# A change to a kernel

A Trainium2 kernel in Tile. Each change is traced through the code before it is run; then its result is given, and at the end why.

## The inputs

From the reference program:

~~~python
D_MODEL = 1024
BATCH = 1
SEQ = 2048
DEPTH = 1
DEC_BATCH = 1
DEC_SEQ = 64
PAST_LEN = 2048
CHUNK = 64
HEAD_DIM = 64
N_HEADS = 8
N_KV_HEADS = 2
GROUP = N_HEADS // N_KV_HEADS
ATTN_WIDTH = N_HEADS * HEAD_DIM
KV_WIDTH = N_KV_HEADS * HEAD_DIM
WINDOW = 128
WIN_CACHE = min(WINDOW, PAST_LEN)
ROPE_THETA = 10000.0
RET_HEADS = 4
RET_HEAD_DIM = 128
RET_WIDTH = RET_HEADS * RET_HEAD_DIM
RET_THETA = 10000.0
MIX_WIDTH = ATTN_WIDTH + RET_WIDTH
D_FF = 4 * D_MODEL
EPS = 1e-6
SPLITS = [ATTN_WIDTH,
          ATTN_WIDTH + KV_WIDTH,
          ATTN_WIDTH + 2 * KV_WIDTH,
          ATTN_WIDTH + 2 * KV_WIDTH + RET_WIDTH,
          ATTN_WIDTH + 2 * KV_WIDTH + 2 * RET_WIDTH,
          ATTN_WIDTH + 2 * KV_WIDTH + 3 * RET_WIDTH]
IN_WIDTH = ATTN_WIDTH + 2 * KV_WIDTH + 4 * RET_WIDTH
kernel_name = 'hymba_swa_sink_retention_stream_step'
_drawn_inputs = setup_inputs
def setup_inputs(seed: int = 0) -> dict:
    key = jax.random.key(seed)
    ks = jax.random.split(key, 16)
    f32 = jnp.float32
    x_prompt = jax.random.normal(ks[0], (BATCH, SEQ, D_MODEL), f32)
    x_sample = jax.random.normal(ks[1], (DEC_BATCH, DEC_SEQ, D_MODEL), f32)
    cache_k = jax.random.normal(ks[2], (DEPTH, DEC_BATCH, WIN_CACHE, N_KV_HEADS, HEAD_DIM), f32)
    cache_v = jax.random.normal(ks[3], (DEPTH, DEC_BATCH, WIN_CACHE, N_KV_HEADS, HEAD_DIM), f32)
    state_ret = jax.random.normal(ks[4], (DEPTH, DEC_BATCH, RET_HEADS, RET_HEAD_DIM, RET_HEAD_DIM), f32)
    norm1 = 1.0 + 0.05 * jax.random.normal(ks[5], (DEPTH, D_MODEL), f32)
    w_in = jax.random.normal(ks[6], (DEPTH, D_MODEL, IN_WIDTH), f32) * D_MODEL ** -0.5
    sinks = 0.5 * jax.random.normal(ks[7], (DEPTH, N_HEADS), f32)
    w_out = jax.random.normal(ks[8], (DEPTH, MIX_WIDTH, D_MODEL), f32) * MIX_WIDTH ** -0.5
    norm2 = 1.0 + 0.05 * jax.random.normal(ks[9], (DEPTH, D_MODEL), f32)
    w_up = jax.random.normal(ks[10], (DEPTH, D_MODEL, D_FF), f32) * D_MODEL ** -0.5
    w_down = jax.random.normal(ks[11], (DEPTH, D_FF, D_MODEL), f32) * D_FF ** -0.5
    norm_f = 1.0 + 0.05 * jax.random.normal(ks[12], (D_MODEL,), f32)
    return {'x_prompt': x_prompt, 'x_sample': x_sample, 'cache_k': cache_k, 'cache_v': cache_v,
            'state_ret': state_ret, 'norm1': norm1, 'w_in': w_in, 'sinks': sinks, 'w_out': w_out,
            'norm2': norm2, 'w_up': w_up, 'w_down': w_down, 'norm_f': norm_f}
def setup_inputs(seed=0):
    import zlib
    import numpy as np
    out = dict(_drawn_inputs(seed))
    spreads = {}
    factors = {'sinks': 64.0}
    for name, (base, spread) in spreads.items():
        noise = np.random.default_rng([zlib.crc32(name.encode()), seed]).standard_normal(out[name].shape)
        drawn = base * np.exp(spread * noise) if base else spread * noise
        out[name] = __import__('jax').numpy.asarray(drawn.astype(out[name].dtype))
    for name, factor in factors.items():
        out[name] = (out[name] * factor).astype(out[name].dtype)
    return out
~~~

## The kernel

This version passes the check below. Parts that the changes do not touch are left out, as marked.

~~~python
import math
from contextlib import ExitStack
import numpy as np
import concourse.bass as bass
import concourse.tile as tile
from concourse import mybir
from concourse.masks import make_identity
from concourse._compat import with_exitstack
F32 = mybir.dt.float32
F32R = mybir.dt.float32r
AF = mybir.ActivationFunctionType
ALU = mybir.AluOpType
AX = mybir.AxisListType
PS = bass.MemoryType.PSUM
DR = bass.MemoryType.DRAM
D = 1024
FF = 4096
SEQ = 2048
DEC = 64
NTOK = SEQ + DEC
NT = SEQ // 128 + 1
EPS = 1e-6
CN = (384, 512, 512)
C0 = (0, 384, 896)
WP = sum(CN)
NB = 352
NBLK = NTOK // NB
NP = 3
PN = 2 * NB
ORDER = (1, 6, 5, 7, 2, 4, 3)
_LOG_G = np.log1p(-np.exp2(np.float32(-5.0) - np.arange(4, dtype=np.float32))).astype(np.float32)
@with_exitstack
def body(ctx, tc, xt, xd, xtok, w1, wout, wup, wdn, gains, sinks, ck, cv, sret, rot, rdec, qdec, dmask,
         yT, nkp, nvp, nrp, nks, nvs, nrs):
    nc = tc.nc
    NK = D // 128
    cp = ctx.enter_context(tc.tile_pool(name="const", bufs=1))
    dp = ctx.enter_context(tc.tile_pool(name="scratch", bufs=1, space=DR))
    late, early, order = ExitStack(), ExitStack(), ExitStack()
    mscr = dp.tile([8, 128, NTOK], F32, name="mscr")
    hscr = dp.tile([NK, 128, NTOK], F32, name="hscr")
    ascr = dp.tile([NP, 7, 128, 4, NB], F32, name="ascr")
    vscr = dp.tile([NP, 7, 128, 16, NB], F32, name="vscr")
    uscr = dp.tile([4, 128, 16, 512], F32, name="uscr")
    sscr = dp.tile([4, 4, 128, 2048], F32, name="sscr")
    idf = cp.tile([128, 128], F32, name="idf")
    make_identity(nc, idf)
    idr = cp.tile([128, 128], F32R, name="idr")
    nc.vector.tensor_copy(idr, idf)
    ones = cp.tile([128, 128], F32R, name="ones")
    nc.vector.tensor_scalar(ones, idf, 0.0, 1.0, op0=ALU.mult, op1=ALU.add)
    gsb = cp.tile([128, 3, NK], F32, name="gsb")
    sk = cp.tile([128, 2, 4], F32, name="sk")
    nsk = cp.tile([128, 2, 4], F32, name="nsk")
    mhalf = cp.tile([128, 3], F32, name="mhalf")
    nc.gpsimd.memset(mhalf, -0.5)
    ss = cp.tile([128, NT], F32, name="ss")
    rs = cp.tile([128, NT], F32, name="rs")
    hrs = cp.tile([128, NT], F32, name="hrs")
    rsv = cp.tile([128, NT, 4], F32, name="rsv")
    def pool(**kw):
        return tc.tile_pool(reuse_waits="tile", **kw)
    qp = ctx.enter_context(tc.tile_pool(name="qp", bufs=8))
    quads = [0]
    def quad(name, dt=F32R, tag=None):
        quads[0] += 1
        return qp.tile([128, 4, NB], dt, name=name, tag=tag or "qab"[1 + (quads[0] - 1) // 8 % 2])
    def split_scaled(t, x, g):
        nc.scalar.activation(t[:, 0], x, AF.Copy, scale=g)
        nc.vector.scalar_tensor_tensor(t[:, 1], x, g, t[:, 0].bitcast(F32), op0=ALU.mult, op1=ALU.subtract)
    k1 = late.enter_context(tc.tile_pool(name="k1", bufs=1))
    wk = late.enter_context(tc.tile_pool(name="wk", bufs=1))
    wB = early.enter_context(tc.tile_pool(name="wB", bufs=8, side="right"))
    xp = early.enter_context(tc.tile_pool(name="xp", bufs=2, side="right"))
    zp = ctx.enter_context(tc.tile_pool(name="zp", bufs=3, space=PS))
    pp = ctx.enter_context(tc.tile_pool(name="pp", bufs=5, space=PS))
    tabs = {}
    last_pool = [None]
    def load_tables(ph):
        h = slice(2 * ph, 2 * ph + 2)
        eng = nc.gpsimd if ph else nc.sync
        qd = k1.tile([128, 2, 128], F32, name="qd")
        dm = k1.tile([128, 2, 128], F32, name="dm")
        dms = k1.tile([64, 2, 64], F32, name="dms")
        eng.dma_start(qd, qdec[:, h])
        eng.dma_start(dm, dmask[:, h])
        eng.dma_start(dms, dmask[0:64, 4 + 2 * ph:6 + 2 * ph, 0:64])
        tabs[ph] = qd, dm, dms
    rd = k1.tile([128, 2, 4], F32, name="rd")
    def load_w(ph, c, k, spare=False, tag=None):
        n = CN[c]
        x = qp.tile([128, 4, NB], F32, name="wraw", tag="b").rearrange("p a n -> p (a n)") if spare else \
            wk.tile([128, 2, 384 if tag == "p" else 256], F32, name="waraw", tag=tag).rearrange("p a n -> p (a n)") if tag else \
            xp.tile([128, 512], F32, name="raw", bufs=6)
        nc.sync.dma_start(x[:, :n], w1[ph, :, k, C0[c]:C0[c] + n])
        return x[:, :n]
    def weights(ph, c, raws=(), ks=range(NK)):
        out = []
        n = CN[c]
        for k in ks:
            x = raws[k]
            s = wB.tile([128, 2, n], F32R, name=f"w1_{ph}_{c}_{k}", tag="c0") if c == 0 else \
                quad(f"w1_{ph}_{c}_{k}", tag="qab"[c]).rearrange("p a n -> p (a n)")[:, :1024].rearrange("p (a n) -> p a n", a=2)
            split_scaled(s, x, gsb[:, 0, k:k + 1])
            out.append(s)
        return out
    def tok(t):
        return t * 128, (128 if t < NT - 1 else DEC)
    def load_x(t, first=False, tag="xr"):
        t0, T = tok(t)
        xr = xp.tile([128, NK, 128], F32, name="xr", tag=tag, bufs=1)
        if T < 128:
            xr = xr.rearrange("p k t -> p (k t)")[:, :NK * T].rearrange("p (k t) -> p k t", k=NK)
        if not first:
            nc.sync.dma_start(xr, xt[:, :, t0:t0 + T] if T == 128 else xd)
        return xr
    def split_x(t, xr, first=False):
        t0, T = tok(t)
        xh = xp.tile([128, NK, 128], F32R, name="xh")
        xl = xp.tile([128, NK, 128], F32R, name="xl") if T == 128 else None
        for a in (slice(0, 4), slice(4, 8)) if first else (slice(0, 8),):
            h = xh[:, a, :T]
            l = xl[:, a, :] if T == 128 else xh[:, a, 64:128]
            nc.scalar.activation(h, xr[:, a, :T], AF.Copy)
            (nc.vector if first else nc.gpsimd).tensor_sub(l, xr[:, a, :T], h.bitcast(F32))
        return xh, xl
    def load_aux(ph, t, tag="xk"):
        t0, T = tok(t)
        rt = xp.tile([128, 384], F32, name="rt")
        if ph == 0:
            xk = xp.tile([128, D], F32, name="xk", tag=tag, bufs=1)
            nc.sync.dma_start(xk[:T], xtok[t0:t0 + T])
            squares[t] = xk
        nc.sync.dma_start(rt[:T], rot[t0:t0 + T])
        return rt
    squares = {}
    last_act, last_dve = [None], [None]
    def token_norm(t):
        t0, T = tok(t)
        xk = squares.pop(t)
        with tc.issue_after(last_act[0].ins) if last_act[0] is not None else ExitStack():
            nc.scalar.activation(xk[:T], xk[:T], AF.Square, accum_out=ss[:T, t:t + 1])
            ms = means[t] = xp.tile([128, 1], F32, name="ms")
            nc.gpsimd.tensor_scalar(ms[:T], ss[:T, t:t + 1], 1.0 / D, EPS, op0=ALU.mult, op1=ALU.add)
            nc.gpsimd.tensor_tensor(rs[:T, t:t + 1], ms[:T], mhalf[:T, 0:1], op=ALU.pow)
    means = {}
    def token_rest(t):
        t0, T = tok(t)
        ms = means.pop(t)
        nc.gpsimd.tensor_scalar(hrs[:T, t:t + 1], rs[:T, t:t + 1], 0.5, None, op0=ALU.mult)
        nc.gpsimd.tensor_scalar(ss[:T, t:t + 1], ms[:T], 4.0 / 128, None, op0=ALU.mult)
        nc.gpsimd.tensor_scalar(rsv[:T, t, :], rd[:T, 0 if T == 128 else 1, :], rs[:T, t:t + 1], None, op0=ALU.mult)
    def xprep(n):
        if n not in xraw:
            xraw[n] = load_x(tiles[n][1])
        return list(split_x(tiles[n][1], xraw[n]))
    def psum(name, dt=F32):
        return pp.tile([128, 512], dt, name=name, tag="w")
    def rotate(dst, z, T, t, nb, hd, cs):
        h = hd // 2
        r = rs[:T, t:t + 1]
        t1 = wk.tile([128, 512], F32, name="rot1", tag="rot1", bufs=2)[:T, :nb * hd].rearrange(
            "p (b d) -> p b d", d=hd)
        t2 = wk.tile([128, 512], F32, name="rot2", tag="rot2", bufs=2)[:T, :nb * hd].rearrange(
            "p (b d) -> p b d", d=hd)
        c, s = cs[:, 0], cs[:, 1]
        def bc(a, w):
            return a.unsqueeze(1).broadcast_to([T, nb, w])
# ... lines 169 to 172 left out
    def new_kw():
        return wk.tile([128, 2, 256], F32R, name="kw", bufs=2)
    def new_hl():
        return wk.tile([128, 128], F32R, name="hl", bufs=3)
    def keys(xs):
        for x, o in xs:
            for d in (o[0:64, 0], o[64:128, 1]):
                nc.scalar.activation(d, x, AF.Copy)
        yield
        for x, o in xs:
            for d in (o[0:64, 1], o[64:128, 0]):
                nc.vector.tensor_sub(d, x, o[0:64, 0].bitcast(F32))
        yield
    class Att:
        pass
    def att_a(c, ph, t, z0, rt, kw, kw_next, hl_prev):
        t0, T = tok(t)
        c.ph, c.t, c.t0, c.T, c.kw, c.kw_next, c.hl_prev, c.nch = ph, t, t0, T, kw, kw_next, hl_prev, T // 64
        zr = c.zr = wk.tile([128, 6, 64], F32, name="zr", bufs=2)
# ... lines 192 to 196 left out
        vd = c.vd = wk.tile([128, 2, 128], F32R, name="vd", bufs=3)
# ... lines 198 to 212 left out
    def att_b(c):
# ... lines 214 to 224 left out
        qT = c.qT = wk.tile([128, 2, 4, 64], F32R, name="qT")
        xs, parts = [], []
        for h in range(2):
            a, b = slice(64 * h, 64 * h + 64), slice(64 - 64 * h, 128 - 64 * h)
            xs.append(pq[a, 0:256].rearrange("p (j c q) -> p j c q", j=2, q=64)[:, :, :nch])
            parts.append([qT[r, :nch, h::2].rearrange("p c j q -> p j c q") for r in (a, b)])
            nc.scalar.activation(parts[h][0], xs[h], AF.Copy)
        next(k)
        for x, (qh, ql) in zip(xs, parts):
            nc.vector.tensor_sub(ql, x, qh.bitcast(F32))
        if c.kw_next is not None:
            nc.vector.tensor_copy(c.kw_next[:, :, 0:128], c.kw[:, :, 128:256].bitcast(F32))
    def att_c(a):
        t, g, kw, qT, nch = a.t, a.ph, a.kw, a.qT, a.nch
        p = a.p = wk.tile([128, 2, 384], F32, name="p")
        mx = wk.tile([128, 4], F32, name="mx")
        ngm = wk.tile([128, 4], F32, name="ngm")
        sm = wk.tile([128, 4], F32, name="sm")
        es = wk.tile([128, 4], F32, name="es")
# ... lines 244 to 278 left out
    def att_d(a):
# ... lines 280 to 283 left out
        K = 128 if n == 2 and t > 0 else 64
# ... lines 285 to 291 left out
        th = wk.tile([128, 512], F32R, name="ph")
        tl = wk.tile([128, 512], F32R, name="pl")
        tm = wk.tile([128, 2, 256], F32R, name="pm")
# ... lines 295 to 305 left out
    def att_e(a):
# ... lines 307 to 309 left out
        for c in range(nch):
            for i, (l, r) in enumerate(a.parts[c]):
                nc.tensor.matmul(po[:, 256 * c:256 * c + 256], l, r, start=i == 0, stop=i == len(a.parts[c]) - 1)
        ob = wk.tile([64, 512], F32, name="ob")
        nc.scalar.activation(ob[:, :nu * 128], po[64:128, :nu * 128], AF.Copy)
        mix = wk.tile([128, 2, 2, 64], F32, name="mix", bufs=2)
        def view(x, h):
            return x[:64, :nu * 128].rearrange("d (c p h q) -> d h p c q", p=2, h=2, q=64)[:, h]
# ... lines 318 to 321 left out
    def ret_a(c, ph, t, z1, rt):
        t0, T = tok(t)
        c.rt0, c.rT, c.rt_, c.h0 = t0, T, t, 2 * ph
        cs = rt[:T, 128:384].rearrange("p (a d) -> p a d", a=2)
        qk = c.qk = wk.tile([128, 4, 128], F32, name="qk", bufs=2)
        rotate(qk[:T], z1[:T].rearrange("p (b d) -> p b d", d=128), T, t, 4, 128, cs)
    def ret_v(c, z2):
        t, T, h0 = c.rt_, c.rT, c.h0
        vs = c.vs = wk.tile([128, 2, 128], F32, name="vs")
        for h in range(2):
            nc.scalar.activation(vs[:T, h], z2[:T, h * 128:h * 128 + 128], AF.Copy,
                                 scale=rsv[:T, t, h0 + h:h0 + h + 1])
        gz = z2[:T, 256:512]
        sig = wk.tile([128, 256], F32, name="sig")
        last_act[0] = nc.scalar.activation(sig[:T], gz, AF.Tanh, scale=hrs[:T, t:t + 1])
        c.sil = sig
        nc.vector.scalar_tensor_tensor(sig[:T], sig[:T], 1.0, gz, op0=ALU.add, op1=ALU.mult)
    def ret_b(c):
        T, h0, qk = c.rT, c.h0, c.qk
        pt = psum("ptr")
        for b in range(4):
            nc.tensor.transpose(pt[:, b * 128:b * 128 + T], qk[:T, b], idf[:T, :T])
        pv = pt.rearrange("p (b n) -> p b n", b=4)[:, :, :T]
        c.rqT = wk.tile([128, 2, 128], F32, name="rqT")
        c.rkT = wk.tile([128, 2, 128], F32, name="rkT")
        nc.vector.tensor_mul(c.rqT[:, :, :T], pv[:, 0:2], tabs[c.ph][0][:, :, :T])
        nc.scalar.activation(c.rkT[:, :, :T], pv[:, 2:4], AF.Copy)
    def ret_c(c):
        T, h0 = c.rT, c.h0
        pss = psum("pss")
        for h in range(2):
            nc.tensor.matmul(pss[:T, h * 128:h * 128 + T], c.rkT[:, h, :T], c.rqT[:, h, :T], start=True, stop=True)
        sd = c.sd = wk.tile([128, 2, 128], F32, name="sd")
        msk = tabs[c.ph][1 if T == 128 else 2]
        nc.vector.tensor_mul(sd[:T, :, :T], pss[:T, :256].rearrange("p (h n) -> p h n", h=2)[:, :, :T], msk)
    def ret_d(c, old):
# ... lines 358 to 367 left out
        s2 = wk.tile([128, 2], F32, name="s2")
        rr = wk.tile([128, 2], F32, name="rr")
        ro = c.ro = wk.tile([128, 2, 128], F32, name="ro")
# ... lines 371 to 375 left out
        for h in range(2):
            o = pst[:, h * 128:h * 128 + 128]
            st = wk.tile([128, 128], F32, name=f"st{h}", bufs=2)
# ... lines 379 to 382 left out
                nc.vector.scalar_tensor_tensor(st, old[h], gC, o, op0=ALU.mult, op1=ALU.add)
            new.append(st)
            if t >= NT - 2:
                nc.gpsimd.dma_start((nrp if t == NT - 2 else nrs)[h0 + h], st)
        for h in range(2):
            nc.vector.scalar_tensor_tensor(ro[:T, h], pr[:T, h * 128:h * 128 + 128], rr[:T, h:h + 1],
                                           c.sil[:T, h * 128:h * 128 + 128], op0=ALU.mult, op1=ALU.mult)
        return new
    def ret_e(c):
        T, h0, t0 = c.rT, c.h0, c.rt0
        prt = psum("prt")
        for h in range(2):
            nc.tensor.transpose(prt[:, h * 128:h * 128 + T], c.ro[:T, h], idf[:T, :T])
        mr = wk.tile([128, 2, 128], F32, name="mr")
        nc.scalar.activation(mr[:, :, :T], prt[:, :256].rearrange("p (h n) -> p h n", h=2)[:, :, :T], AF.Copy)
        nc.gpsimd.dma_start(mscr[4 + h0:6 + h0, :, t0:t0 + T].rearrange("f p n -> p f n"), mr[:, :, :T])
    def load_cache(ph):
        cf = wk.tile([128, 2, 64], F32, name="cf")
        (nc.gpsimd if ph else nc.sync).dma_start(cf[:, 0], cv[:, ph])
        (nc.gpsimd if ph else nc.sync).dma_start(cf[:, 1], ck[:, ph])
        return cf
    def cache_prep(cf):
        hl = new_hl()
        nc.scalar.activation(hl[:, 0:64], cf[:, 0], AF.Copy)
        nc.vector.tensor_sub(hl[:, 64:128], cf[:, 0], hl[:, 0:64].bitcast(F32))
        return hl
    caches = {}
    ws = {}
    st_hist = {}
    att = {}
    kws = {}
    xs = {}
    def load_states(ph):
        for h in range(2):
            st = wk.tile([128, 128], F32, name=f"sts{h}")
            nc.sync.dma_start(st, sret[2 * ph + h])
            st_hist.setdefault((ph, NT - 2, "in"), []).append(st)
    def get_states(ph, t):
        return st_hist.get((ph, t - 1, "in") if t == NT - 1 else (ph, t - 1))
    stages = dict(att_b=att_b, att_c=att_c, att_d=att_d, att_e=att_e, ret_b=ret_b, ret_c=ret_c, ret_e=ret_e)
    def do_stage(name, ph, t):
        c = att[ph, t]
        if name == "att_a":
            if (ph, t) not in kws:
                kws[ph, t] = new_kw()
            if t < NT - 2:
                kws[ph, t + 1] = new_kw()
            if t == NT - 1:
                c.cf = caches.pop(ph, None) or load_cache(ph)
            hl_prev = cache_prep(c.cf) if t == NT - 1 else (att[ph, t - 1].hl if t else None)
            att_a(c, ph, t, c.z[0], xs[ph, t][2], kws[ph, t], kws[ph, t + 1] if t < NT - 2 else None, hl_prev)
        elif name == "ret_a":
            ret_a(c, ph, t, c.z[1], xs[ph, t][2])
        elif name == "ret_v":
            ret_v(c, c.z[2])
        elif name == "ret_d":
            st_hist[ph, t] = ret_d(c, get_states(ph, t))
        else:
            stages[name](c)
    mixes = {}
    def split(h, l, x):
        nc.scalar.activation(h, x, AF.Copy)
        return nc.vector.tensor_sub(l, x, h.bitcast(F32))
    wlast = [None]
    def load_mix(p, f, raw):
        raw = raw[:, :PN]
        nc.sync.dma_start(raw, mscr[f, :, p * PN:p * PN + PN])
        t = quad("mhl").rearrange("p (a n) t -> p a (n t)", a=2)
        split(t[:, 0], t[:, 1], raw)
        mixes.setdefault(p, []).append(t)
    LAT = dict(z0=4.3, b_c=3.4, c_d=6.0, d_e=4.27, z1=3.56, rb_c=1.82, rc_d=1.63, z2_d=1.76, rd_e=5.0, z2_e=4.91, buf=2.43)
    COST = dict(att_b=0.25, att_c=0.85, att_d=0.66, att_e=0.72, ret_b=0.44, ret_c=0.44, ret_d=1.3, ret_e=0.22)
    clock = [0.0]
    done = {}
    queue = []
    def ready(name, n):
        def at(st, m, lat):
            if m < 0:
                return 0.0
            return done[st, m] + LAT[lat] * slow.get(n, 1.0) if (st, m) in done else None
        need = dict(
            att_b=[("z0", n, "z0"), ("att_c", n - 1, "buf"), ("att_e", n - (1 if tiles[n][1] == S else 2), "buf")],
            att_c=[("att_b", n, "b_c"), ("att_d", n - 1, "buf")],
            att_d=[("att_c", n, "c_d"), ("att_e", n - 1, "buf")],
            att_e=[("att_d", n, "d_e")],
            ret_b=[("z1", n, "z1"), ("ret_c", n - 1, "buf"), ("ret_d", n - 2, "buf")],
            ret_c=[("ret_b", n, "rb_c"), ("ret_d", n - 1, "buf")],
            ret_d=[("ret_c", n, "rc_d"), ("z2", n, "z2_d"), ("ret_e", n - 1, "rc_d")],
            ret_e=[("ret_d", n, "rd_e"), ("z2", n, "z2_e")])[name]
        ts = [at(*x) for x in need]
        return None if any(x is None for x in ts) else max(ts)
    def run_ready(limit):
        while True:
            best = None
            for st in queue:
                r = ready(st[0], st[1])
                if r is not None and r <= limit and (best is None or r < best[0]):
                    best = (r, st)
            if best is None:
                return
            r, st = best
            queue.remove(st)
            clock[0] = max(clock[0], r) + COST[st[0]]
            do_stage(st[0], st[2], st[3])
            done[st[0], st[1]] = clock[0]
    def group(ph, t, ci, n_):
        if ci == 0:
            att[ph, t] = Att()
            att[ph, t].z = {}
            queue.extend((st, n_, ph, t) for st in COST)
        xh, xl = xs[ph, t][:2]
        n = CN[ci]
        z = zp.tile([128, 512], F32, name="z")
        for k in range(NK):
            run_ready(clock[0])
            s = ws[ph, ci][k]
            wh, wl = s[:, 0], s[:, 1]
            nc.tensor.matmul(z[:, :n], xh[:, k], wh, start=k == 0, stop=False)
            nc.tensor.matmul(z[:, :n], xh[:, k], wl, start=False, stop=k == NK - 1 and xl is None)
            if xl is not None:
                nc.tensor.matmul(z[:, :n], xl[:, k], wh, start=False, stop=k == NK - 1)
            clock[0] += (2 if xl is None else 3) * n * 0.4237e-3
        if xl is None:
            zb = wk.tile([64, 512], F32, name="zb", tag="ob")
            zz = wk.tile([64, 512], F32, name="zz")
            nc.scalar.activation(zb[:, :n], z[64:128, :n], AF.Copy)
            nc.vector.tensor_add(zz[:, :n], z[0:64, :n], zb[:, :n])
            z = zz
        done[f"z{ci}", n_] = clock[0] + (0.6 if (ci, n_) == (0, 0) else 0)
        att[ph, t].z[ci] = z
        if (n_, ci) != (1, 0):
            do_stage(("att_a", "ret_a", "ret_v")[ci], ph, t)
        else:
            del done["z0", 1]
        if (n_, ci) == (0, 1):
            do_stage("att_a", *tiles[1])
            done["z0", 1] = clock[0]
    slow = {0: 2.4, 1: 2.4, **dict.fromkeys((2, 4, 15, 16, 17, 18, 20, 32), 2.0)}
    S = NT - 1
    units = [(0, u) for u in [(S, 0)] + [(t,) for t in range(1, S - 2)] + [(S - 2, S - 1)]]
    units += [(1, u) for u in [(0, 1)] + [(t,) for t in range(2, S - 1)] + [(S - 1, S)]]
    tiles = [(ph, t) for ph, u in units for t in u]
    groups = [(ph, t, ci) for ph, u in units for ci in range(3) for t in u]
    last_use = {(ph, ci): max(i for i, g in enumerate(groups) if (g[0], g[2]) == (ph, ci))
                for ph in range(2) for ci in range(3)}
    order.enter_context(tc.manual_schedule(engines={mybir.EngineType.PE, mybir.EngineType.SP}))
    idle = psum("idle")
    for _ in range(18):
        nc.tensor.matmul(idle[:, 0:128], idr, ones, start=True, stop=True)
    a, b = tiles[:2]
    xraw = {0: load_x(a[1], True)}
    def load_part(n, k):
        t0, T = tok(tiles[n][1])
        (nc.sync if n else nc.scalar).dma_start(xraw[n][:, k:k + 4, :T], xt[:, k:k + 4, t0:t0 + T] if T == 128 else xd[:, k:k + 4])
    load_part(0, 0)
    nc.scalar.dma_start(gsb, gains)
    load_part(0, 4)
    first = cp.tile([128, 3], F32, name="first")
    nc.scalar.activation(first, mhalf, AF.Copy)
    raws = [load_w(0, 0, k, True) for k in range(NK)]
    x0 = split_x(a[1], xraw[0], True)
    ws[0, 0] = weights(0, 0, raws)
    xraw[1] = load_x(b[1], True, "xk")
    for k in range(2):
        load_part(1, 4 * k)
    x1 = split_x(b[1], xraw[1], True)
    raws = [load_w(0, 1, k, True) for k in range(NK)]
    xs[a] = [*x0, load_aux(*a, "xr")]
    nc.sync.dma_start(rd, rdec)
    ws[0, 1] = weights(0, 1, raws)
    token_norm(a[1])
    raws = [load_w(0, 2, k, tag=(None, None, None, "ph", "pl", "pm", "p")[k]) for k in range(NK - 1)]
    caches[0] = load_cache(0)
    xs[b] = [*x1, load_aux(*b)]
    token_norm(b[1])
    raws.append(load_w(0, 2, NK - 1))
    load_states(0)
    nc.sync.dma_start(sk, sinks)
    nc.gpsimd.tensor_scalar(nsk, sk, -1.0, None, op0=ALU.mult)
    ws[0, 2] = weights(0, 2, raws, range(4))
    def blocks(u):
        j = slice(4 * (u % 4), 4 * (u % 4) + 4)
        return [[x[k, :, j].rearrange("p j c -> p (j c)") if u < 4 else x[k, u - 4] for k in range(4)]
                for x in ((uscr, wup) if u < 4 else (sscr, wdn))]
    COPIES = (("S1", "L21", 0), ("S3", "L11", 2), ("S2", "S1", 12), ("S4", "S2", 24))
    SUMS = (("S1", "L22", 4), ("S3", "L21", 6), ("S2", "L11", 16), ("S4", "L12", 28))
    def sum_step(u, dst, src, half):
        S, L = blocks(u)
        at = dict(zip(("S1", "S2", "S3", "S4", "L11", "L12", "L21", "L22"), S + L))
        if half is None:
            with tc.issue_after(last_pool[0].ins):
                nc.gpsimd.dma_start(at[dst], at[src], accum_op=ALU.add, max_dma_last_dim=8192)
        else:
            c = slice(half * 1024, half * 1024 + 1024)
            nc.sync.dma_start(at[dst][:, c], at[src][:, c])
    change = groups.index((0, S - 2, 0)) - 2
    where = [i for i in range(groups.index((0, 1, 2)), len(groups)) if not change <= i < change + 14]
    PIECES = {3: ((0, 0), (0, 1)), 4: ((0, 2), (0, 3)), 5: ((0, 4), (0, 5), (1, 0), (1, 1)),
              6: ((0, 6), (0, 7), (1, 2), (1, 3)), 7: ((1, 4), (1, 5), (2, 0), (2, 1)),
              8: ((1, 6), (1, 7), (2, 2), (2, 3)), 9: ((2, 4), (2, 5)), 10: ((2, 6), (2, 7))}
    RING = [(c, k) for c in range(3) for k in range(6 if c else NK)]
    ahead = {c: {} for c in range(3)}
    coming = iter(RING)
    def load_ring(n):
        for _ in range(n):
            ck = next(coming, None)
            if ck is not None:
                ahead[ck[0]][ck[1]] = load_w(1, *ck)
    def load_pair(c):
        x = xp.tile([128, 2, 512], F32, name="xk", bufs=1)
        nc.sync.dma_start(x, w1[1, :, 6:8, C0[c]:C0[c] + 512])
        ahead[c].update({6: x[:, 0], 7: x[:, 1]})
    sums = {}
    for u in range(8):
        for dst, src, g in SUMS:
            sums.setdefault(where[7 * u + g], []).append((u, dst, src, None))
        for dst, src, g in COPIES:
            for half in range(2):
                sums.setdefault(where[7 * u + g + half], []).append((u, dst, src, half))
    aux = []
    first_wo = []
    prepared = 0
    for i, (ph, t, ci) in enumerate(groups):
        n_ = tiles.index((ph, t))
        if i == 1:
            load_tables(0)
            with tc.issue_after(last_dve[0].ins):
                ws[0, 2] += weights(0, 2, raws, range(4, NK))
        if (ph, t, ci) == (1, S - 1, 0):
            load_states(1)
        for n in (n_ + 1, n_ + 2):
            if n < len(tiles) and tiles[n] not in xs and (n == n_ + 1 or ci == 2 and groups[i + 1][1] != t
                                                          and groups[i + 1][2] == 2):
                xs[tiles[n]] = xprep(n)
                aux.append((i + (groups[i + 1][:2] == (ph, t)), tiles[n]))
                prepared = i
        n = len(xs)
        if n < len(tiles) and n not in xraw and i >= (prepared + 2 if tiles[n] != (1, 1) else change + 7):
            xraw[n] = load_x(tiles[n][1])
        for u in [u for u in squares if (0, u) in tiles[:n_ + 2] and ci == 0 or (0, u) == tiles[n_]]:
            token_norm(u)
        if aux and aux[0][0] <= i:
            u = aux.pop(0)[1]
            xs[u].append(load_aux(*u))
        if i == change:
            load_ring(6)
        if i == change + 4:
            load_pair(1)
        if i == change + 6:
            n = len(xs)
            assert tiles[n] == (1, 1) and n not in xraw
            xraw[n] = load_x(1)
        group(ph, t, ci, n_)
        for x in sums.pop(i, ()):
            sum_step(*x)
        if (ph, ci) == (0, 2) and i == last_use[0, 2]:
            load_tables(1)
        todo = PIECES.get(i - change, ())
        for c, k in todo:
            ws.setdefault((1, c), []).extend(weights(1, c, ahead[c], (k,)))
        load_ring(sum(x in RING for x in todo))
        if (1, 7) in todo:
            load_pair(2)
        if i == last_use[1, 1]:
            for f in range(8):
                load_mix(0, f, wB.tile([128, 768], F32, name="mraw", tag="c0"))
            raw = xp.tile([128, 1024], F32, name="wo0raw", tag="xr", bufs=1)
            nc.sync.dma_start(raw, wout[0])
            for a in range(2):
                w = xp.tile([128, 2, 512], F32R, name="wo0", tag=("xl", "xk")[a], bufs=2 - a)
                first_wo.append((w[:, 0], w[:, 1]))
            for a in range(2):
                split(*first_wo[a], raw[:, a * 512:a * 512 + 512])
    assert not sums
    nc.sync.dma_start(nks[0:64], ck[64:128])
    nc.sync.dma_start(nvs[0:64], cv[64:128])
    early.close()
    wr = ctx.enter_context(pool(name="wr", bufs=6, side="right"))
    upper = ExitStack()
    wp = upper.enter_context(pool(name="wp", bufs=8, side="right"))
    opened = ExitStack()
    P = {}
    add, sub = nc.vector.tensor_add, nc.vector.tensor_sub
    def wslot(name):
        return wp.tile([128, 2, 512], F32R, name=name, tag="w")
    def rawslot(name):
        return wr.tile([128, 1024], F32, name=name, tag="wr")
    def arslot(name, dt=F32):
        return P["ar"].tile([128, 4, NB], dt, name=name, tag="ar")
    class Norm:
        def split(self, dst, acc, r, t):
            self.dst, self.n, self.m, self.y = dst, acc.shape[-1], t[0], t[1]
            self.h, self.l = r
            nc.vector.tensor_copy(self.h, acc)
            sub(self.l, acc, self.h.bitcast(F32))
        def sums(self):
            self.pn = []
            for c in range(0, self.n, NB):
                pn_ = psum("pn_")[:, :NB]
                nc.tensor.matmul(pn_, ones, self.h[:, c:c + NB], start=True, stop=False)
                nc.tensor.matmul(pn_, ones, self.l[:, c:c + NB], start=False, stop=True)
                self.pn.append(pn_)
        def power(self):
            m, y = self.m, self.y
            for i, pn_ in enumerate(self.pn):
                nc.vector.tensor_scalar(m[:, i * NB:i * NB + NB], pn_, 1.0 / D, EPS, op0=ALU.mult, op1=ALU.add)
            nc.scalar.activation(y, m, AF.Sqrt)
            nc.vector.reciprocal(y, y)
            nc.vector.tensor_mul(m, m, y)
            nc.vector.tensor_mul(m, m, y)
            nc.vector.tensor_scalar(m, m, -0.5, 1.5, op0=ALU.mult, op1=ALU.add)
            nc.vector.tensor_mul(self.dst, y, m)
    def right_sums(r, t):
        sub(t[:, 0:2], r[:, 0:2], r[:, 1::2])
        add(t[:, 2], r[:, 3], t[:, 0])
        sub(t[:, 3], r[:, 2], t[:, 2])
    RIGHT = {1: 0, 2: 1, 3: 2, 5: 3, 7: 4, 6: 5, 4: 6}
    LEFT = {5: 0, 6: 1, 7: 2, 3: 3}
    PLAIN = {1: 0, 2: 1, 4: 3}
    def load_wout(d):
        raw = rawslot("woraw")
        nc.sync.dma_start(raw, wout[d])
        out = []
        for i in range(2):
            s = wslot("wo")
            wlast[0] = split(s[:, 0], s[:, 1], raw[:, i * 512:i * 512 + 512])
            out.append((s[:, 0], s[:, 1]))
        return out
    def out_part(p, hooks):
        n0 = p * PN
        acc = None
        for d in range(NK):
            w = wnext.pop()
            if (p, d) != (NP - 1, NK - 1):
                wnext.append(load_wout((d + 1) % NK))
            mix = mixes[p]
            xres = P["op"].tile([128, PN], F32, name="xres", bufs=3) if P else rawslot("xres")[:, :PN]
            nc.sync.dma_start(xres, xt[:, d, n0:n0 + PN])
            for b in range(2):
                cs = slice(b * NB, b * NB + NB)
                po = zp.tile([128, 512], F32, name="y", tag="z") if d % 2 or not P else psum("y")
                for f in range(8):
                    if not P:
                        run_ready(clock[0])
                        clock[0] += 0.48
                    wh, wl = (w[f // 4][a][:, f % 4 * 128:f % 4 * 128 + 128] for a in range(2))
                    mh, ml = mix[f][:, 0, cs], mix[f][:, 1, cs]
                    nc.tensor.matmul(po[:, :NB], wh, mh, start=f == 0, stop=False)
                    nc.tensor.matmul(po[:, :NB], wh, ml, start=False, stop=False)
                    nc.tensor.matmul(po[:, :NB], wl, mh, start=False, stop=f == 7)
                with ExitStack() if P else tc.issue_after(wlast[0].ins):
                    add(xres[:, cs], po[:, :NB], xres[:, cs])
            nc.sync.dma_start(hscr[d, :, n0:n0 + PN], xres)
            sq = P["rp"].tile([128, PN], F32, name="sq", bufs=2) if P else rawslot("sq")[:, :PN]
            nc.scalar.activation(sq, xres, AF.Square)
            if acc is not None:
                nc.gpsimd.tensor_add(sq, sq, acc)
            acc = sq
            for h in hooks.get(d, ()):
                h()
        return acc
    def norm_part(p, slot):
        n = Norm()
        def split():
            r, t = (slot(*x).rearrange("p (a n) t -> p a (n t)", a=2) for x in (("nr", F32R), ("nt", F32)))
            n.split(P["rs2"][:, p * PN:p * PN + PN], accs[p], (r[:, 0], r[:, 1]), (t[:, 0], t[:, 1]))
        return split, n.sums, n.power
    def a_sums(p, slot):
        n0 = p * PN
        r, t = {}, {}
        def load(k):
            r[k] = slot("ra")
            nc.sync.dma_start(r[k].rearrange("p (i n) t -> p i (n t)", i=2),
                              hscr.rearrange("(i k) p n -> k p i n", i=2)[k, :, :, n0:n0 + PN])
        def compute(k):
            t[k] = slot("ta")
            for i in range(2):
                x = r[k][:, 2 * i:2 * i + 2].rearrange("p n t -> p (n t)")
                nc.vector.scalar_tensor_tensor(x, x, gsb[:, 1, 4 * i + k:4 * i + k + 1], P["rs2"][:, n0:n0 + PN],
                                               op0=ALU.mult, op1=ALU.mult)
            right_sums(r[k], t[k])
        def store(k):
            nc.sync.dma_start(ascr[p, 0, :, k], r[k][:, 0])
            nc.sync.dma_start(ascr[p, 1:3, :, k].rearrange("o p n -> p o n"), r[k][:, 2:4])
            nc.sync.dma_start(ascr[p, 3:7, :, k].rearrange("o p n -> p o n"), t[k])
        return load, compute, store
    def a_load(p, i):
        r = arslot("rr")
        nc.sync.dma_start(r, ascr[p, RIGHT[i]])
        return r
    def a_split(r):
        h, l = quad("ah"), quad("al")
        split(h, l, r)
        return h, l
    A, accs, wnext = {}, {}, []
    def later(f, *a):
        return lambda: f(*a)
    def opslot(name, dt=F32):
        return P["op"].tile([128, 4, NB], dt, name=name, tag="as", bufs=5)
    def next_mix(p, f):
        load_mix(p, f, rawslot("mraw"))
    def phase1_done():
        while queue:
            run_ready(1e9)
        order.close()
        late.close()
        P["ar"] = ctx.enter_context(pool(name="ar", bufs=2))
        P["rp"] = upper.enter_context(pool(name="rp", bufs=1, side="right"))
        P["op"] = opened.enter_context(pool(name="op", bufs=1, side="right"))
        P["rs2"] = P["rp"].tile([128, NTOK], F32, name="rs2")
    wnext.append(first_wo)
    hooks = {d: [later(next_mix, 1, 2 * (d - 2) + k) for k in range(2)] for d in range(2, 6)}
    hooks[2].insert(0, phase1_done)
    accs[0] = out_part(0, hooks)
    n = norm_part(0, opslot)
    steps = a_sums(0, opslot)
    hooks = {d: [] for d in range(NK)}
    for d in range(3):
        hooks[d].append(n[d])
    for k in range(4):
        hooks[2 + k] += [later(next_mix, 2, 2 * k + x) for x in range(2)]
        hooks[3 + k].append(later(steps[1], k))
    for k in range(4):
        hooks[4 + k].insert(0, later(steps[2], k))
        hooks[2 + k].append(later(steps[0], k))
    accs[1] = out_part(1, hooks)
    n = norm_part(1, opslot)
    hooks = {d: [] for d in range(NK)}
    for d in range(3):
        hooks[4 + d].append(n[d])
    rr = []
    def a_next(k):
        if k > 1:
            A[0, ORDER[k - 2]] = a_split(rr.pop(0))
        rr.append(a_load(0, ORDER[k]))
    for k in range(6):
        hooks[max(k - 1, 0)].append(later(a_next, k))
    accs[2] = out_part(2, hooks)
    a_next(6)
    for i in ORDER[5:]:
        A[0, i] = a_split(rr.pop(0))
    opened.close()
    def up_weights(j):
        src = {}
        for n, i in enumerate(ORDER):
            if n % 2 == 0:
                r = rawslot("upr")
            x = r[:, n % 2 * 512:n % 2 * 512 + 512]
            nc.sync.dma_start(x, wup[PLAIN[i], :, j] if i in PLAIN else uscr[LEFT[i], :, j])
            src[i] = x
        return src
    def up_pair(p, j, after):
        src = up_weights(j)
        a, b, c = psum("a"), psum("b"), zp.tile([128, 512], F32, name="c", tag="z")
        bank = {1: a, 2: a, 6: b, 7: b, 4: b, 5: c, 3: c}
        pc, u2, u3 = (up.tile([128, NB], F32, name=n, bufs=2) for n in ("pc", "u2", "u3"))
        C = up.tile([128, 8, NB], F32, name="C", bufs=2)
        for i in ORDER:
            w = wslot("wu")
            split(w[:, 0], w[:, 1], src[i])
            ah, al = A[p, i]
            o = bank[i][:, :NB]
            for k in range(4):
                wh, wl = (w[:, x, k * 128:k * 128 + 128] for x in range(2))
                nc.tensor.matmul(o, wh, ah[:, k], start=k == 0 and i in (1, 6, 5), stop=False, skip_group_check=True)
                nc.tensor.matmul(o, wh, al[:, k], start=False, stop=False, skip_group_check=True)
                nc.tensor.matmul(o, wl, ah[:, k], start=False, stop=k == 3 and i in (2, 4, 3), skip_group_check=True)
            if i == 1:
                nc.scalar.activation(pc, o, AF.Copy)
# ... lines 852 to 863 left out
        V = C[:, 0:4]
# ... lines 865 to 869 left out
    with pool(name="up", bufs=1, side="right") as up:
        for p in range(NP):
            def after(i):
                if j == 15 and p + 1 < NP:
                    A[p + 1, i] = a_split(a_load(p + 1, i))
            for j in range(16):
                up_pair(p, j, after)
                if p == 0 and j == 0:
                    n2 = norm_part(2, arslot)
                if p == 0 and 1 <= j <= 3:
                    n2[j - 1]()
                if p + 1 < NP:
                    if j == 4:
                        steps = a_sums(p + 1, arslot)
                    if 4 <= j < 12 and j % 2 == 0:
                        steps[0](j // 2 - 2)
                    elif 4 < j < 12:
# ... lines 887 to 892 left out
    DOWN = (1, 2, 6, 7, 4, 5, 3)
    count = [0]
    def bank():
        count[0] += 1
        return (zp.tile([128, 512], F32, name="y", tag="z") if count[0] % 8 in (1, 4, 7) else psum("y"))[:, :NB]
    def left(i, d, first=False):
        out = []
        for g in range(2):
# ... lines 901 to 903 left out
            if first:
                w = [wr.tile([128, 1024], F32R, name="wd0", tag="wr") for _ in range(2)]
            else:
                x = wd.tile([128, 2, 1024], F32R, name="wd", tag="wd")
# ... lines 908 to 911 left out
    def right(p, i, c):
        r = arslot("rv")
        nc.sync.dma_start(r, vscr[p, RIGHT[i], :, 4 * c:4 * c + 4])
        h, l = quad("vh"), quad("vl")
        split(h, l, r)
        return h, l
    def residual(p, q):
        i, n = q // 10 - 1, q % 10 - 1
        t = xp2.tile([128, 4, NB], F32, name=f"H{q}")
        n0 = p * PN + n * NB
        nc.sync.dma_start(t, hscr[4 * i:4 * i + 4, :, n0:n0 + NB].rearrange("k p n -> p k n"))
        return t
    def tmp(name, dt):
        return xp2.tile([128, NB], dt, name=name)
    def final_norm(n0, acc, ys):
        n = Norm()
        rs = tmp("ry", F32)
        def scale():
            n.power()
            for i, y in enumerate(ys):
                for k in range(4):
                    nc.vector.scalar_tensor_tensor(y[:, k], y[:, k], gsb[:, 2, 4 * i + k:4 * i + k + 1], rs,
                                                   op0=ALU.mult, op1=ALU.mult)
                nc.sync.dma_start(yT[4 * i:4 * i + 4, :, n0:n0 + NB].rearrange("k p n -> p k n"), y)
        return (lambda: n.split(rs, acc, (tmp("nah", F32R), tmp("nal", F32R)), (tmp("nm", F32), tmp("ny", F32)))), \
            n.sums, scale
    class Sum:
        def __init__(self):
            self.acc = None
        def __call__(self, y):
            if self.acc is None:
                self.acc = xp2.tile([128, NB], F32, name="acc", bufs=2)
                nc.scalar.activation(self.acc, y, AF.Square)
                return
            sq = xp2.tile([128, NB], F32, name="sq", bufs=2)
            nc.scalar.activation(sq, y, AF.Square)
            nc.gpsimd.tensor_add(self.acc, self.acc, sq)
    CUTS = ((0, 128), (128, 256), (256, NB))
    def last_norm(n0, parts, ys):
        pt = [bank() for _ in CUTS]
        for i, x in enumerate(parts):
            for j, (a, e) in enumerate(CUTS):
                nc.tensor.matmul(pt[j][:e - a, 0:2], x[:, a:e], onesf[:, 0:2], start=i == 0, stop=i == len(parts) - 1)
        m = tmp("nm", F32)
        for j, (a, e) in enumerate(CUTS):
# ... lines 957 to 971 left out
    W = {steps[0]: left(*steps[0][1:], True)}
    R = {prods[0]: [right(0, DOWN[0], c) for c in range(4)]}
    pending = {}
    for n, (p, i, d) in enumerate(steps):
        last = p == NP - 1
        if d == 0 and i == DOWN[0]:
            H = {q: residual(p, q) for q in (11, 21, 22, 12)}
            X1 = xp2.tile([128, 4, NB], F32, name="X1")
            U3 = xp2.tile([128, 4, NB], F32, name="U3")
            s1, s2 = Sum(), Sum()
        if n + 1 < len(steps):
            W[steps[n + 1]] = left(*steps[n + 1][1:])
        m = prods.index((p, i)) + 1
        if m < len(prods):
            R.setdefault(prods[m], []).append(right(*prods[m], d))
        w, v = W.pop((p, i, d)), R[p, i]
# ... lines 988 to 1016 left out
        elif i == 3 and last and d == 3:
            s2.last = xp2.tile([128, NB], F32, name="sq", bufs=2)
# ... lines 1019 to 1021 left out
        elif i == 3:
            add(h[12], o, h[12])
            s2(h[12])
        if last and i in (5, 3):
            q = 22 if i == 5 else 12
            g = 4 * (q // 10 - 1) + d
            nc.scalar.activation(h[q], h[q], AF.Copy, scale=gsb[:, 2, g:g + 1])
        if n in pending:
            pending.pop(n)()
        if d == 3 and (i == 4 or i == 3 and not last):
            steps3 = final_norm(p * PN, s1.acc, (H[11], H[21])) if i == 4 else \
                final_norm(p * PN + NB, s2.acc, (H[12], H[22]))
# ... lines 1034 to 1036 left out
_FA = np.array([
# ... lines 1038 to 1042 left out
_FR = np.array([
# ... lines 1044 to 1052 left out
def _rot_table():
    pos = np.arange(NTOK).astype(np.float32)[:, None]
    out = []
    for f in (_FA, _FR):
        ang = (pos * f[None, :]).astype(np.float32).astype(np.float64)
        c, s = np.cos(ang), np.sin(ang)
        out += [c, c, -s, s]
    return np.ascontiguousarray(np.concatenate(out, axis=1).astype(np.float32))
def _decay_tables():
    lg = _LOG_G.astype(np.float64)
    i = np.arange(128.0)
    rd = np.zeros((128, 2, 4))
    for a, C in enumerate((128, 64)):
        rd[:, a, :] = np.exp(lg[None, :] * (C - 1 - i)[:, None]) * 128.0 ** -0.5
    qd = np.broadcast_to(np.exp(lg[:, None] * (i + 1)[None, :])[None], (128, 4, 128))
    causal = (i[None, :] >= i[:, None]).astype(np.float64)
    dm = np.concatenate([causal[:, None, :] * np.exp(-lg * C)[None, :, None] for C in (128, 64)], axis=1)
    return [np.ascontiguousarray(a.astype(np.float32)) for a in (rd, qd, dm)]
_OUT_SHAPES = [(8, 128, NTOK), (128, 2, 64), (128, 2, 64), (4, 128, 128), (128, 2, 64), (128, 2, 64), (4, 128, 128)]
def _arrays(x_prompt, x_sample, cache_k, cache_v, state_ret, norm1, w_in, sinks, w_out, norm2, w_up, w_down, norm_f):
# ... lines 1073 to 1077 left out
    for ph in range(2):
# ... lines 1079 to 1084 left out
        phs.append(wp.reshape(8, 128, WP).transpose(1, 0, 2))
    w1 = f(np.stack(phs, 0))
    wup = f(np.asarray(w_up)[0].reshape(2, 4, 128, 2, 16, 128).transpose(3, 0, 2, 4, 1, 5).reshape(4, 128, 16, 512))
    wout = f(np.asarray(w_out)[0].reshape(8, 128, 8, 128).transpose(2, 1, 0, 3).reshape(8, 128, 1024))
# ... lines 1089 to 1093 left out
    rd, qd, dm = _decay_tables()
    return dict(xt=xt, xd=f(xt[:, :, SEQ:]), xtok=f(xa), w1=w1, wout=wout, wup=wup, wdn=wdn,
                gains=gains, sinks=sk, ck=f(np.asarray(cache_k)[0, 0]), cv=f(np.asarray(cache_v)[0, 0]),
                sret=f(np.asarray(state_ret)[0, 0]), rot=_rot_table(), rdec=rd, qdec=qd, dmask=dm)
def kernel(**inputs):
# ... lines 1099 to 1103 left out
    for name, a in ins.items():
        arrays[f"in_{name}"] = a
        args.append(nc.dram_tensor(f"in_{name}", a.shape, mybir.dt.from_np(a.dtype), kind="ExternalInput").ap())
    for i, shape in enumerate(_OUT_SHAPES):
        args.append(nc.dram_tensor(f"out_{i}", shape, F32, kind="ExternalOutput").ap())
    with tile.TileContext(nc, schedule_with_timeline_sim=True) as tc:
        body(tc, *args)
    r = run_bass_kernel_spmd(nc, [arrays], core_ids=[0])
    o = [np.asarray(r.results[0][f"out_{i}"]) for i in range(len(_OUT_SHAPES))]
    y = np.ascontiguousarray(o[0].reshape(D, NTOK).T)
    return (y[None, :SEQ], y[None, SEQ:], o[1][None, None], o[2][None, None], o[3][None, None],
            o[4][None, None], o[5][None, None], o[6][None, None])
~~~

## The check

Each version is built for the chip and then run in the instruction-level simulator with its race detector on. The run must end, and the outputs must be finite and agree with the reference within bounds. A version can fail by a data race, a semaphore race, a deadlock, NaN or inf, wrong values, a read of memory that it has not written, or a refusal by the build. The simulator fills memory that was never written with NaN and refuses most reads of bytes that still belong to an earlier tile. Tile gives a tile its slot at its first write; tiles of one tag take their slots in the order in which the code first writes them, while other ready work may be reordered; a deadlock over slots is found when the kernel is built. The race detector takes semaphore waits and drains, with what follows from them, as order. Queue order serves between TensorE's matmuls and transposes, except in the row-tile case below; on another engine it does not order a compute instruction's write after an earlier compute instruction's read, whatever the distance. It also counts as data races, when nothing orders them, two engines on one PSUM bank and 32-partition quadrant, reads included; two matmuls from different row tiles of one tiling mode into one bank and quadrant; and two Pool instructions in which different Q7 cores both read or both write the same 16 partitions, the cores being counted from each operand's start partition. A wait on an engine's compute instruction covers its earlier compute instructions. Most reads of SBUF or PSUM bytes last written under another tensor's name are refused, padding included.

## Change 1, to the kernel above

~~~diff
--- before.py
+++ after.py
@@ -580,18 +580,13 @@
     PIECES = {3: ((0, 0), (0, 1)), 4: ((0, 2), (0, 3)), 5: ((0, 4), (0, 5), (1, 0), (1, 1)),
               6: ((0, 6), (0, 7), (1, 2), (1, 3)), 7: ((1, 4), (1, 5), (2, 0), (2, 1)),
               8: ((1, 6), (1, 7), (2, 2), (2, 3)), 9: ((2, 4), (2, 5)), 10: ((2, 6), (2, 7))}
-    RING = [(c, k) for c in range(3) for k in range(6 if c else NK)]
     ahead = {c: {} for c in range(3)}
-    coming = iter(RING)
+    coming = iter([(c, k) for c in range(3) for k in range(NK)])
     def load_ring(n):
         for _ in range(n):
             ck = next(coming, None)
             if ck is not None:
                 ahead[ck[0]][ck[1]] = load_w(1, *ck)
-    def load_pair(c):
-        x = xp.tile([128, 2, 512], F32, name="xk", bufs=1)
-        nc.sync.dma_start(x, w1[1, :, 6:8, C0[c]:C0[c] + 512])
-        ahead[c].update({6: x[:, 0], 7: x[:, 1]})
     sums = {}
     for u in range(8):
         for dst, src, g in SUMS:
@@ -627,11 +622,8 @@
         if i == change:
             load_ring(6)
         if i == change + 4:
-            load_pair(1)
-        if i == change + 6:
-            n = len(xs)
-            assert tiles[n] == (1, 1) and n not in xraw
-            xraw[n] = load_x(1)
+            n = tiles.index((1, 1))
+            xraw[n] = load_x(1, tag="xk")
         group(ph, t, ci, n_)
         for x in sums.pop(i, ()):
             sum_step(*x)
@@ -640,9 +632,7 @@
         todo = PIECES.get(i - change, ())
         for c, k in todo:
             ws.setdefault((1, c), []).extend(weights(1, c, ahead[c], (k,)))
-        load_ring(sum(x in RING for x in todo))
-        if (1, 7) in todo:
-            load_pair(2)
+        load_ring(len(todo))
         if i == last_use[1, 1]:
             for f in range(8):
                 load_mix(0, f, wB.tile([128, 768], F32, name="mraw", tag="c0"))
~~~

### Trace

1. The diff, hunk by hunk.
 - Hunk 1: `RING` and `load_pair` go. `coming` now yields all 24 pairs (c, k), so k = 6, 7 of c = 1, 2 pass through tag `raw` (6 slots of [128, 512] F32) and no longer through tag `xk`.
 - Hunk 2: at `i == change + 4`, `load_x(1, tag="xk")` replaces `load_pair(1)`. The `change + 6` load under tag `xr`, with its assert, goes.
 - Hunk 3: `load_ring(len(todo))` replaces the filtered count, and `load_pair(2)` goes.

2. Numbers for the loop. NT = 17, S = 16. Unit (16, 0) gives groups 0-5, tiles 1 to 13 give 6-44, and (14, 15) gives 45-50: (14,0), (15,0), (14,1), (15,1), (14,2), (15,2). Phase 1 starts with 51 = (1,0,0), 52 = (1,1,0), 53-54 ci = 1, 55-56 ci = 2. So `change` = 45 - 2 = 43. The tile list has (0,14) at 15, (0,15) at 16, (1,0) at 17, (1,1) at 18.

3. Is every raw weight loaded before `weights` reads `ahead[c][k]`? Replay:
 - i = 43: load 00-05.
 - i = 46: use 00, 01; load 06, 07.
 - i = 47: use 02, 03; load 10, 11.
 - i = 48: use 04, 05, 10, 11; load 12-15.
 - i = 49: use 06, 07, 12, 13; load 16, 17, 20, 21.
 - i = 50: use 14, 15, 20, 21; load 22-25.
 - i = 51: use 16, 17, 22, 23; load 26, 27; the iterator ends.
 - i = 52: use 24, 25. i = 53: use 26, 27.
 Each key exists at its use. Further calls get None from `next(coming, None)` and do nothing. Group 53 needs c = 1 complete (done at 51) and group 55 needs c = 2 complete (done at 53).

4. Is the data the same? The pair read `w1[1, :, 6:8, C0[c]:C0[c] + 512]`. `load_w(1, c, k)` reads `w1[ph, :, k, C0[c]:C0[c] + n]` with n = 512 for c = 1, 2. Those are the same columns; each operand of `split_scaled` is [128, 512] F32 as before. Append order per c is k = 0 to 7, so `ws[1, c][k]` indexes correctly.

5. Can the six `raw` slots lock up? After each load call the live count is 6: at 48, ten loaded and eight used leave 06, 07, then four more. At 51, 22 loaded less 20 used leave 2, and two loads make 4. With slots taken from whatever is free, each SP load waits only on splits already emitted.
 Suppose slots rotated strictly instead. Load number 20 (24, at i = 50) would take the slot of number 14 (16), which is used only at i = 51, after this load in the code. Would that close a cycle? Weight 16's split needs its own raw (SP, i = 49), `gsb`, and an `a` quad released by phase 0, c = 1, whose last group is 48. None of those comes after load 24 on SP, and ACT and DVE are not under `manual_schedule`, which names only PE and SP. No cycle in either case.

6. The destinations. c = 0 writes `wB` tag `c0` from i = 46, behind group 46, the last use of (0, 0). c = 1 begins at i = 48, after group 48. c = 2 begins at i = 50, after group 50. PIECES is not changed, so the waits of these writes are those of the base.

7. Is `xk` free at i = 47, with one buffer? Its writers near there are phase-0 `load_aux` calls. At i = 42 tile 15 is prepared and its aux loaded at 43; its `token_norm(14)` comes at 45. Also at 45, `xprep(16)` and, with offset 0, `load_aux(0, 15)`, which follows that norm in the code. At 46, `(0, u) == tiles[n_]` holds for 15, so `token_norm(15)` pops it; its Square is the only reader and writes in place. The i = 47 load therefore follows the last access, and the wait for that Square is one the removed `load_pair(1)` had at the same place.
 The Square is placed after `last_act`, set by the already issued `att_a` of (0,14), which rests on PE group 45. Nothing there needs a later SP instruction.

8. Does anything else take `xk` while (1,1) sits in it? `load_aux` allocates it only `if ph == 0`; tile (1,0), prepared at 46 because n = n_ + 1 = 17, is phase 1 and takes only `rt`. `load_pair` is gone. The next user is `first_wo` with `tag=("xl", "xk")[a]` at `last_use[1, 1]`, well after 51. The live interval is 47 to 51.

9. Is (1,1) read from the right buffer, once? At 46 `len(xs)` becomes 18. The general line asks `i >= change + 7` = 50 for tile (1,1), and by then 18 is in `xraw`. At 51, n_ = 17 and n = 18 is not in `xs`, so `xprep(18)` splits `xraw[18]`. T = 128, so `load_x` keeps [128, 8, 128] F32, 4096 bytes, which equals `xk` [128, 1024] F32; the DMA reads `xt[:, :, 128:256]`. The whole tile is written before ACT and Pool read it, both in SBUF.

10. The removed `xr` use. Tile 17 takes `xr` at 46; its split waits for the `xh` slot of (0,14), released after group 49. The next `xr` load is tile 19, called at i = 52 by `xprep(19)`. It now waits for tile 17's split instead of tile 18's, which is an earlier event. PE groups 47-50 need neither, so SP blocking there holds nobody they need. The split of 18 needs the `xh` of (0,15), free after group 50; the order of first writes 17, 18, 19 remains.

11. Space: no tag grows. `raw` stays at 6 x 2048 bytes, `xk` and `xr` at 4096 each. The name `n` set in the block is reassigned before its next read in the loop. `tiles.index((1, 1))` = 18, as the old assert stated. Left-out lines touch none of these buffers as far as the printed calls show.

12. Weighing: no missing key, no overlapping tenant of `xk`, no backward SP wait, the same values. The riskiest access is the i = 47 DMA into `xk`, closed by `token_norm(u)` having taken tile 15 at i = 46 and by `if ph == 0` in `load_aux`. Residual doubt is slot handling in the scheduler around the out-of-order `raw` releases, where step 5 found no cycle. The forecast is a pass.

Verdict before the run: it passes the check (chance of passing: 91 in 100).

### Result

The version passed the check. It also gave the right result on a Trainium2 chip.

## Why change 1 passed

A near version deadlocked:

~~~text
DeadlockException: Deadlock detected!
Tile qd_4287 (needed by I-4290, InstDMACopy from kernel.py::85) is waiting for a slot of tag 'qd' (without tag= or offset=, a tile's tag is its name) of pool 'k1' (bufs=1); all of that tag's slots are held by qd_325.
Tile dm_4288 (needed by I-4291, InstDMACopy from kernel.py::86) is waiting for a slot of tag 'dm' (without tag= or offset=, a tile's tag is its name) of pool 'k1' (bufs=1); all of that tag's slots are held by dm_326.
Tile xk_3831 (needed by I-3832, InstDMACopy from kernel.py::132) is waiting for a slot of tag 'xk' (without tag= or offset=, a tile's tag is its name) of pool 'xp' (bufs=1); all of that tag's slots are held by xr_3682.
[cut]
~~~

From that version to this one:

~~~diff
--- before.py
+++ after.py
@@ -622,4 +622,5 @@
         if i == change:
             load_ring(6)
+        if i == change + 4:
             n = tiles.index((1, 1))
             xraw[n] = load_x(1, tag="xk")
~~~

`xk` in `xp` has one buffer, and the new `load_x(1, tag="xk")` keeps it until the split of (1,1) at `i` = 51. The last phase-0 tenant, the `load_aux` tile of (0,15), is allocated at `i` = 45 and read by `token_norm(15)` at 46. The line `if i == change + 4:` puts the new tenant at `i` = 47, after both. Later phase-1 `load_aux` calls skip `xk` because of `if ph == 0:`.

The near version made the same call under `i == change`, `i` = 43. Its message shows the result: `xk_3831` waits for tag `xk`, held by `xr_3682`. By name and tag, the holder is most likely the (1,1) tile and the waiter the aux tile of (0,15). SP is under `manual_schedule`, so the load of (1,0), called at `i` = 46, lies behind the blocked aux DMA. The split of (1,1) comes later still, after that of (1,0) in the order of `xh` first writes, and is what would free `xk`. That closes a cycle. The waits of `qd_4287` and `dm_4288` are likely downstream, since the old tables cannot be released.

The rule, from the message and the scheduling facts, is that a one-buffer slot must not be given to a tenant whose release depends on a later tenant in the same issue order.

The trace in hindsight. The forecast was right. Steps 7 and 8 decided it: the aux tile of (0,15) takes `xk` at `i` = 45, its norm follows at 46, the new load comes at 47, and no phase-1 aux load uses the tag. The pass settles the doubt in step 5 about `raw` releases: up to six tiles live, and load 24 issued at `i` = 50 while 16 is used at 51, build without a deadlock. It also settles the `xr` order in step 10. Step 11 rested in a small part on left-out lines, with only the printed calls to go by.

To carry over. When a long-lived prefetch moves into a one-buffer tag on a manually ordered queue, list every other first write to that tag up to the prefetch's last reader, and check that the last earlier tenant is both loaded and consumed in code before the prefetch is issued.
